# A change to a kernel

A Trainium2 kernel in raw Bass for eight cores. Each change is traced through the code before it is run; then its result is given, and at the end why.

## The inputs

From the reference program:

~~~python
D_MODEL = 2048
BATCH = 16
SEQ = 2048
DEPTH = 1
PLE_DIM = 256
GLA_HEADS = 4
GLA_DK = D_MODEL // 16
GLA_DV = D_MODEL // 8
GLA_RANK = 16
GLA_TAU = 16.0
GLA_CHUNK = 64
SWA_Q_HEADS = 16
SWA_KV_HEADS = 4
SWA_HEAD_DIM = D_MODEL // 32
WINDOW = 128
D_FF = 4 * D_MODEL
EPS = 1e-6
NEG = -1e30
BRANCH_A_WIDTH = GLA_HEADS * GLA_DV
BRANCH_B_WIDTH = SWA_Q_HEADS * SWA_HEAD_DIM
SPLIT_SIZES = [
    GLA_HEADS * GLA_DK,
    GLA_HEADS * GLA_DK,
    GLA_HEADS * GLA_DV,
    GLA_HEADS * GLA_DV,
    GLA_RANK,
    SWA_Q_HEADS * SWA_HEAD_DIM,
    SWA_KV_HEADS * SWA_HEAD_DIM,
    SWA_KV_HEADS * SWA_HEAD_DIM,
    D_MODEL,
    D_MODEL,
]
IN_WIDTH = sum(SPLIT_SIZES)
SPLITS = [int(s) for s in np.cumsum(SPLIT_SIZES)[:-1]]
kernel_name = "hybrid_gla_swa_sink_alibi_block"
def setup_inputs(seed: int = 0) -> dict:
    key = jax.random.key(seed)
    ks = jax.random.split(key, 20)
    f32 = jnp.float32
    def nrm(k, shape, scale):
        return jax.random.normal(k, shape, f32) * scale
    def gain(k, shape):
        return 1.0 + 0.05 * jax.random.normal(k, shape, f32)
    return {
        "x": nrm(ks[0], (BATCH, SEQ, D_MODEL), 1.0),
        "p": nrm(ks[1], (DEPTH, BATCH, SEQ, PLE_DIM), 1.0),
        "norm_mix": gain(ks[2], (DEPTH, D_MODEL)),
        "w_in": nrm(ks[3], (DEPTH, D_MODEL, IN_WIDTH), D_MODEL ** -0.5),
        "w_decay": nrm(ks[4], (DEPTH, GLA_RANK, GLA_HEADS * GLA_DK), GLA_RANK ** -0.5),
        "b_decay": nrm(ks[5], (DEPTH, GLA_HEADS * GLA_DK), 0.1),
        "gla_norm": gain(ks[6], (DEPTH, GLA_DV)),
        "attn_sinks": nrm(ks[7], (DEPTH, SWA_Q_HEADS), 0.5),
        "w_branch_a": nrm(ks[8], (DEPTH, BRANCH_A_WIDTH, D_MODEL), BRANCH_A_WIDTH ** -0.5),
        "w_branch_b": nrm(ks[9], (DEPTH, BRANCH_B_WIDTH, D_MODEL), BRANCH_B_WIDTH ** -0.5),
        "w_out": nrm(ks[10], (DEPTH, D_MODEL, D_MODEL), D_MODEL ** -0.5),
        "norm_mlp": gain(ks[11], (DEPTH, D_MODEL)),
        "w_up": nrm(ks[12], (DEPTH, D_MODEL, D_FF), D_MODEL ** -0.5),
        "w_down": nrm(ks[13], (DEPTH, D_FF, D_MODEL), D_FF ** -0.5),
        "norm_ple": gain(ks[14], (DEPTH, D_MODEL)),
        "w_ple_gate": nrm(ks[15], (DEPTH, D_MODEL, D_MODEL), D_MODEL ** -0.5),
        "w_ple_proj": nrm(ks[16], (DEPTH, PLE_DIM, D_MODEL), PLE_DIM ** -0.5),
        "norm_final": gain(ks[17], (D_MODEL,)),
    }
~~~

## The kernel

This version passes the check below. Parts that the changes do not touch are left out, as marked.

~~~python
import math
import numpy as np
import concourse.bass as bass
import concourse.mybir as mybir
from concourse.bass_utils import run_bass_kernel_spmd
F32 = mybir.dt.float32
I32 = mybir.dt.int32
BF16 = mybir.dt.bfloat16
AF = mybir.ActivationFunctionType
ALU = mybir.AluOpType
AX = mybir.AxisListType
D = 2048
T = 512
EPS = 1e-6
N_CORES = 8
SLOPES = [2.0 ** (-8.0 * (h + 1) / 16.0) for h in range(16)]
INF = float("inf")
C_GAIN, C_SINK, C_GN, C_TRI, C_DIST, C_ID, C_END = 0, 64, 80, 336, 464, 720, 848
A_QT, A_KT, A_VT, A_G2 = 0, 4096, 8192, 16384
A_YAT, A_YBT = 24576, 32768
A_PB0, A_PTB0, A_T = 40960, 45056, 49152
A_ATT_END = 55296
A_XB = 32768
A_STG = A_ATT_END
QUARTER = 1152
NSTG = 5
A_END = A_STG + NSTG * QUARTER * 4
SLAB = 4608
RING = 3
MORE = 2
CONV_TILES = 3
SAME_ENG_WAR = False
def _esz(dt):
    return 2 if dt == BF16 else 4
def _iv(ap):
    pat = ap.ap
    row = pat[0][0]
    off = ap.offset
    lo = off % row if row > 0 else off
    ext = 1
    for s, c in pat[1:]:
        ext += (c - 1) * abs(s)
    e = _esz(ap.dtype)
    name = ap.tensor.name
    if name.startswith("bank"):
        return (name, 0, 2048)
    return (name, lo * e, (lo + ext) * e)
def _fsz(ap):
    n = 1
    for s, c in ap.ap[1:]:
        n *= c
    return n
class _Eng:
    def __init__(self, name, sem):
        self.name = name
        self.sem = sem
        self.count = 0
        self.waited = {}
        self.ops = []
        self.t = 0.0
class Sched:
    def __init__(self, nc):
        self.nc = nc
        self.eng = {}
        for n in ("pe", "act", "dve", "pool", "sp"):
            self.eng[n] = _Eng(n, nc.alloc_semaphore("prog_" + n))
        self.segs = {}
        self.tok_t = {}
        self.dma_t = 0.0
    def _split(self, key, x):
        L = self.segs.setdefault(key, [])
        for i, s in enumerate(L):
            if s[0] < x < s[1]:
                L.insert(i + 1, [x, s[1], s[2], dict(s[3])])
                s[1] = x
                return
    def _cover(self, key, lo, hi):
        self._split(key, lo)
        self._split(key, hi)
        return [s for s in self.segs.setdefault(key, []) if s[0] >= lo and s[1] <= hi]
# ... lines 81 to 96 left out
    def _commit(self, tok, reads, writes):
# ... lines 98 to 102 left out
        for (key, lo, hi) in writes:
            L = self.segs.setdefault(key, [])
# ... lines 105 to 109 left out
    def _fill(self, key, lo, hi, w, rtok):
        L = self.segs.setdefault(key, [])
# ... lines 112 to 124 left out
    def _waits(self, e, toks):
        need = {}
        for (sem, v), kind in toks:
# ... lines 128 to 133 left out
        for sem, v in need.items():
            if e.waited.get(sem, 0) < v:
                e.waited[sem] = v
                out.append((sem, v))
        return out
    def _when(self, e, toks):
        t = 0.0
        for tok, kind in toks:
            x = self.tok_t.get(tok, 0.0)
            if tok[0] is not e.sem:
                x += 0.12
            elif e.name == "pe":
                continue
            if x > t:
                t = x
        return t
    def ready(self, en, reads=(), writes=()):
        e = self.eng[en]
        return self._when(e, self._deps([_iv(a) for a in reads], [_iv(a) for a in writes]))
    def op(self, en, fn, reads=(), writes=(), signal=True, extra=(), cost=0.1):
        e = self.eng[en]
        r = [_iv(a) for a in reads]
        w = [_iv(a) for a in writes]
        toks = self._deps(r, w) + [(t, "w") for t in extra]
        waits = self._waits(e, toks)
        tok = (e.sem, e.count + 1)
        if signal:
            e.count += 1
        e.pending = not signal
        e.t = max(e.t, self._when(e, toks)) + cost
        self.tok_t[tok] = e.t + (0.12 if en == "pe" else 0.0)
        e.ops.append((waits, fn, (e.sem, 1) if signal else None))
        self._commit(tok, r, w)
        return tok
    def dma(self, en, out, in_, dsem, nbytes, sb_reads=(), sb_writes=(), extra=()):
        e = self.eng[en]
        r = [_iv(a) for a in sb_reads]
        w = [_iv(a) for a in sb_writes]
        toks = self._deps(r, w) + [(t, "w") for t in extra]
        if dsem[1] > 0:
            toks.append(((dsem[0], dsem[1]), "w"))
        waits = self._waits(e, toks)
        dsem[1] += 16
        tok = (dsem[0], dsem[1])
        e.t = max(e.t, self._when(e, toks)) + 0.06
        self.dma_t = max(self.dma_t, e.t) + nbytes / 330e3
        self.tok_t[tok] = self.dma_t + 2.0
        kw = {"max_dma_last_dim": 8192} if en == "pool" else {}
        e.ops.append((waits, (lambda g, o=out, i=in_: g.dma_start(out=o, in_=i, **kw)), (dsem[0], 16)))
        self._commit(tok, r, w)
        return tok
    def wait_only(self, en, toks):
        e = self.eng[en]
        waits = self._waits(e, [(t, "w") for t in toks])
        if waits:
            e.ops.append((waits, None, None))
    def emit(self, en, g):
        for waits, fn, inc in self.eng[en].ops:
            for sem, v in waits:
                g.wait_ge(sem, v)
            if fn is None:
                continue
            ins = fn(g)
            if inc is not None:
                ins.then_inc(inc[0], inc[1])
def _slab_plan():
    P = []
    def simple(name, w, c0, kc=16, ncols=256, r0=0):
        P.append((name, [(w, r0, kc, c0, ncols, 0, ncols)]))
    for j in range(2):
        simple("gq%d" % j, "w_in", 256 * j)
    for j in range(2):
        simple("gk%d" % j, "w_in", 512 + 256 * j)
    for j in range(4):
        simple("gv%d" % j, "w_in", 1024 + 256 * j)
    for j in range(4):
        simple("gr%d" % j, "w_in", 2048 + 256 * j)
    for i in range(4):
        pcs = []
        for cc in range(2):
            c = 2 * i + cc
            ha = c if c < 4 else 8 + (c - 4)
            hb = ha + 4
            pcs.append(("w_in", 0, 16, 3088 + 64 * ha, 64, 128 * cc, 256))
            pcs.append(("w_in", 0, 16, 3088 + 64 * hb, 64, 128 * cc + 64, 256))
        P.append(("sq%d" % i, pcs))
    simple("sk", "w_in", 4112)
    simple("sv", "w_in", 4368)
    for br, gcol in (("a", 4624), ("b", 6672)):
        for j in range(4):
            simple("g%s%d" % (br, 2 * j), "w_in", gcol + 512 * j)
            simple("g%s%d" % (br, 2 * j + 1), "w_in", gcol + 512 * j + 256)
            simple("%s%d" % (br, j), "w_branch_" + br, 512 * j, kc=8, ncols=512)
    for j in range(8):
        simple("wo%d" % j, "w_out", 256 * j)
    for q in range(4):
        for j in range(8):
            simple("up%d_%d" % (q, j), "w_up", 2048 * q + 256 * j)
        for j in range(8):
            simple("dn%d_%d" % (q, j), "w_down", 256 * j, r0=16 * q)
    for j in range(8):
        P.append(("pg%d" % j, [("w_ple_gate", 0, 16, 256 * j, 256, 0, 256),
                               ("w_ple_proj", 0, 2, 256 * j, 256, 4096, 256)]))
    return P
def _slab_len(pcs):
    return max(off - off % rl + kc * rl for (_, _, kc, _, _, off, rl) in pcs)
def pack_slabs(w):
    plan = _slab_plan()
    wf = np.zeros((len(plan), 128, SLAB), np.float32)
    for s, (name, pcs) in enumerate(plan):
        for (wn, r0, kc, c0, n, off, rl) in pcs:
            base = off - off % rl
            dv = wf[s][:, base:base + kc * rl].reshape(128, kc, rl)
            src = w[wn].reshape(-1, 128, w[wn].shape[1])
            dv[:, :, off % rl:off % rl + n] = src[r0:r0 + kc, :, c0:c0 + n].transpose(1, 0, 2)
    return wf
nc_sched_holder = []
def build(n_seq=2, seq_len=2048):
    NTOK = n_seq * seq_len
    NT = NTOK // T
    TPS = seq_len // T
    nc = bass.Bass("TRN2", target_bir_lowering=False)
    plan = _slab_plan()
    NS = len(plan)
    slab_n = [_slab_len(p[1]) for p in plan]
    x_d = nc.dram_tensor("x", [NT, 128, 16, T], F32, kind="ExternalInput").ap()
    p_d = nc.dram_tensor("p", [NT, 128, 2, T], F32, kind="ExternalInput").ap()
    cst_d = nc.dram_tensor("cst", [128, C_END], F32, kind="ExternalInput").ap()
    wdx_d = nc.dram_tensor("wdx", [17, 512], F32, kind="ExternalInput").ap()
    wgz_f = nc.dram_tensor("wgz_f", [128, 256], F32, kind="ExternalInput").ap()
    wf = nc.dram_tensor("wf", [NS, 128, SLAB], F32, kind="ExternalInput").ap()
    out_d = nc.dram_tensor("out", [NT, 128, 16, T], F32, kind="ExternalOutput").ap()
    wsc = nc.dram_tensor("wsc", [NS, 128, SLAB], BF16).ap()
    S = Sched(nc)
    pe, act_e, dve_e = S.eng["pe"], S.eng["act"], S.eng["dve"]
    A = nc.alloc_sbuf_tensor
    hT = A("hT", [128, 16, T], F32)
    U = [A("u%d" % i, [128, 16, T], BF16) for i in range(2)]
    ring = A("ring", [128, RING, SLAB], BF16)
    cst = A("cst_sb", [128, C_END], F32)
    smask = A("smask", [128, T], BF16)
    identb = A("identb", [128, 128], BF16)
    onesb = A("onesb", [128, 128], BF16)
    wdec = A("wdec", [32, 512], BF16)
    wgz = A("wgz", [128, 16, 16], BF16)
    Sst = A("Sst", [128, 4, 256], F32)
    Sbf = A("Sbf", [128, 4, 256], BF16)
    pT = A("pT", [128, 2, T], BF16)
    sqf = A("sqf", [128, 2, T], F32)
    acc = A("acc", [128, T], F32)
    accb = A("accb", [128, T], BF16)
    rB = A("rB", [128, 2, T], F32)
    fA = A("fA", [128, 4, T], F32)
    st = A("stats", [128, 256], F32)
    skx = A("skx", [128, 2, 640], BF16)
    svx = A("svx", [128, 5, 256], BF16)
    gzx = A("gzx", [32, T], BF16)
    arena = A("arena", [128, A_END // 2], BF16)
    banks = [nc.alloc_psum_tensor("bank%d" % i, [128, 512], F32) for i in range(8)]
    def view(base, off, nbytes, dt, pat=None, **kw):
        flat = base[:] if len(base.shape) == 2 else base[:].rearrange("p a b -> p (a b)")
        if base.dtype != BF16:
            flat = flat.bitcast(BF16)
        a = flat[:, off // 2:(off + nbytes) // 2]
        if dt != BF16:
            a = a.bitcast(dt)
        if pat:
            a = a.rearrange(pat, **kw)
        return a
    def av(off, nbytes, dt, pat=None, **kw):
        return view(arena, off, nbytes, dt, pat, **kw)
    qT = av(A_QT, 4096, BF16, "p (a b) -> p a b", a=4)
    kT = av(A_KT, 4096, BF16, "p (a b) -> p a b", a=4)
    vt = av(A_VT, 8192, BF16, "p (a b) -> p a b", a=4)
    G2 = av(A_G2, 8192, BF16, "p (a b) -> p a b", a=4)
    yaT = av(A_YAT, 8192, BF16, "p (a b) -> p a b", a=8)
    ybT = av(A_YBT, 8192, BF16, "p (a b) -> p a b", a=8)
    mgT = av(A_VT, 16384, BF16, "p (a b) -> p a b", a=16)
    Tt = [av(A_T + 2048 * i, 2048, F32) for i in range(3)]
    ybn = [av(A_T + 2048 * i, 2048, BF16) for i in range(2)]
    Pb = [av(o, 4096, BF16, "p (a b) -> p a b", a=8) for o in (A_PB0, A_G2)]
    PTb = [av(o, 4096, BF16, "p (a b) -> p a b", a=16) for o in (A_PTB0, A_G2 + 4096)]
    zz1 = av(A_VT, 8192, F32, "p (a b) -> p a b", a=8)
    actb = [av(16384 * i, 16384, BF16, "p (a b) -> p a b", a=16) for i in range(2)]
    xb = av(A_XB, 16384, F32, "p (a b) -> p a b", a=8)
    stg = [av(A_STG + 4 * QUARTER * i, 4 * QUARTER, F32) for i in range(NSTG)]
    ktm = [view(hT, 24576 + 1024 * i, 1024, BF16) for i in range(2)]
    gAT = [view(hT, 26624 + 1024 * i, 1024, BF16, "p (a b) -> p a b", a=4) for i in range(2)]
    yat = [view(hT, 28672 + 2048 * i, 2048, BF16) for i in range(2)]
    sqTs = [view(U[i], 0, 8192, BF16, "p (a b) -> p a b", a=8) for i in range(2)]
    zz0s = [view(U[i], 8192, 8192, F32, "p (a b) -> p a b", a=8) for i in range(2)]
    gains = cst[:, C_GAIN:C_GAIN + 64]
    sinks = cst[:, C_SINK:C_SINK + 16]
    gnb = cst[:, C_GN:C_GN + 256]
    trif = cst[:, C_TRI:C_TRI + 128]
    dist8 = cst[:, C_DIST:C_DIST + 256]
    identf = cst[:, C_ID:C_ID + 128]
    nsink = st[:, 240:256]
    def bcast(ap, n):
        return bass.AP(ap.tensor, ap.offset, [list(ap.ap[0]), [0, n]] + [list(d) for d in ap.ap[1:]])
    def mm(out, lhsT, rhs, start=True, stop=True, signal=True):
        return S.op("pe", lambda g: g.matmul(out, lhsT=lhsT, rhs=rhs, start=start, stop=stop),
                    reads=[lhsT, rhs], writes=[out], signal=signal, cost=max(64, _fsz(rhs)) / 2400.0 + 0.003)
    def tr(out, in_, ident, signal=True):
        return S.op("pe", lambda g: g.transpose(out, in_, ident), reads=[in_, ident], writes=[out], signal=signal,
                    cost=0.06)
    def act(out, in_, func, bias=None, scale=None, accum=None):
        kw = {}
        rd = [in_]
        wr = [out]
        c = (_fsz(in_) + 215) / 1200.0
        if bias is not None:
            kw["bias"] = bias
            if not isinstance(bias, (int, float)):
                rd.append(bias)
                c += 0.09
        if scale is not None:
            kw["scale"] = scale
            if not isinstance(scale, (int, float)):
                rd.append(scale)
                c += 0.09
        if accum is not None:
            kw["accum_out"] = accum
            wr.append(accum)
            c += 0.19
        return S.op("act", lambda g: g.activation(out=out, in_=in_, func=func, **kw), reads=rd, writes=wr, cost=c)
    def copy(eng, out, in_):
        if eng == "act":
            return act(out, in_, AF.Copy)
        n = _fsz(in_)
        if eng == "pool":
            c = n * 1.5e-3 + 0.15
        else:
            c = ((n if in_.tensor.name.startswith("bank") else n / 2) + 150) / 960.0
        return S.op(eng, lambda g: g.tensor_copy(out=out, in_=in_), reads=[in_], writes=[out], cost=c)
    def tt(out, in0, in1, op, eng="dve"):
        n = _fsz(in0)
        c = n * 2.2e-3 + 0.1 if eng == "pool" else (n + 150) / 960.0
        return S.op(eng, lambda g: g.tensor_tensor(out=out, in0=in0, in1=in1, op=op), reads=[in0, in1], writes=[out],
                    cost=c)
    def ts(out, in0, s1, s2, op0, op1=None, eng="dve"):
        rd = [in0] + [s for s in (s1, s2) if s is not None and not isinstance(s, (int, float))]
        c = (_fsz(in0) / 2 + 150) / 960.0
        if op1 is None:
            return S.op(eng, lambda g: g.tensor_scalar(out=out, in0=in0, scalar1=s1, scalar2=None, op0=op0),
                        reads=rd, writes=[out], cost=c)
        return S.op(eng, lambda g: g.tensor_scalar(out=out, in0=in0, scalar1=s1, scalar2=s2, op0=op0, op1=op1),
                    reads=rd, writes=[out], cost=c)
    def stt(out, in0, scalar, in1, op0, op1):
        rd = [in0, in1] + ([] if isinstance(scalar, (int, float)) else [scalar])
        return S.op("dve", lambda g: g.scalar_tensor_tensor(out=out, in0=in0, scalar=scalar, in1=in1, op0=op0, op1=op1),
                    reads=rd, writes=[out], cost=(_fsz(in0) + 160) / 960.0)
    def memset(ap, v, eng="dve"):
        return S.op(eng, lambda g: g.memset(ap, v), writes=[ap], cost=0.5)
    rot = {}
    def rotate(name, items):
        i = rot.get(name, 0)
        rot[name] = i + 1
        return items[i % len(items)]
    def dbank():
        return rotate("d", banks[0:4])
    def abank():
        return rotate("a", banks[4:8])
    def tmp():
        return rotate("f", [fA[:, i, :] for i in range(4)])
    def evac(out, in_):
        copy("act" if act_e.t <= dve_e.t else "dve", out, in_)
    streams = []
    background = []
    def poll():
        for s in list(streams):
            n = 0
            while s in streams and n < 2 and s[1]() <= pe.t + 0.2:
                advance(s)
                n += 1
    def advance(s):
        try:
            s[1] = next(s[0])
        except StopIteration:
            streams.remove(s)
    def spawn(gen):
        s = [gen, lambda: 0.0]
        streams.append(s)
        return s
    def drain(which=None):
        while True:
            live = [s for s in streams if which is None or s in which]
            if not live:
                return
            t, i = min((s[1](), i) for i, s in enumerate(live))
            assert t < INF
            advance(live[i])
    def after(reads=(), writes=(), cond=None):
        return lambda: INF if cond is not None and not cond() else S.ready("pe", reads, writes)
    def bg_step(n=1):
        for _ in range(n):
            while background:
                try:
                    next(background[0])
                    break
                except StopIteration:
                    background.pop(0)
    def sem(name):
        return [nc.alloc_semaphore(name), 0]
    xsem = [sem("xld%d" % i) for i in range(4)]
    osem = [sem("ost%d" % i) for i in range(4)]
    psem = sem("pld")
    S.dma("sp", cst[:], cst_d[:, :], sem("cld"), 128 * C_END * 4, sb_writes=[cst[:]])
    for g in range(4):
        dst = hT[:, 4 * g:4 * g + 4, :]
        S.dma("sp", dst, x_d[0][:, 4 * g:4 * g + 4, :], xsem[g], 1 << 20, sb_writes=[dst])
    S.dma("sp", fA[0:17, 0, :], wdx_d[:, :], sem("cld2"), 34816, sb_writes=[fA[0:17, 0, :]])
    S.dma("pool", wgz[:], wgz_f.rearrange("p (kc c) -> p kc c", kc=16), sem("gzl"), 131072, sb_writes=[wgz[:]])
    memset(onesb[:], 1.0)
    memset(smask[:], 1.0)
    memset(smask[:].rearrange("p (c i) -> p c i", c=4)[:, :, 0:1], 0.0)
    memset(gzx[:], 1.0)
    copy("dve", identb[:], identf)
    ts(nsink, sinks, -1.0, None, ALU.mult)
    rot["f"] = 1
    slots = [ring[:, i, :] for i in range(RING)]
    slots += [av(A_STG + 2 * SLAB * i, 2 * SLAB, BF16) for i in range(MORE)]
    rsem = [sem("ring%d" % i) for i in range(RING + MORE)]
    ssem = [sem("stg%d" % i) for i in range(NSTG)]
    wsem = [sem("wb%d" % i) for i in range(RING)]
    slab_ready = [()] * NS
    convq = []
    ld = {"n": 0, "stg": 0}
    total = NT * NS
    free = list(range(RING))
    more = list(range(RING, RING + MORE))
    slot = {}
    def convert(i, q0, q1, sb):
        dst = slots[slot[i]][:, q0:q1]
        src = stg[sb][:, 0:q1 - q0]
        en = min(("dve", "act", "pool"), key=lambda n: S.eng[n].t + {"dve": 0.75, "act": 1.15, "pool": 1.9}[n])
        copy(en, dst, src)
    def write_back(i):
        s = i % NS
        src = slots[slot[i]][:, 0:slab_n[s]]
        slab_ready[s] = (S.dma("sp", wsc[s][:, 0:slab_n[s]], src, wsem[slot[i]], 256 * slab_n[s], sb_reads=[src]),)
    def issue_slab():
        i = ld["n"]
# ... lines 477 to 480 left out
        if t <= back:
            for q0 in range(0, n, QUARTER):
# ... lines 483 to 486 left out
                if len(convq) >= NSTG:
                    flush_conv(len(convq) - NSTG + 1)
                S.dma("sp", dst, wf[s][:, q0:q1], ssem[sb], 512 * (q1 - q0), sb_writes=[dst])
                convq.append((i, lambda a=(i, q0, q1, sb): convert(*a)))
        else:
            dst = slots[slot[i]][:, 0:n]
            S.dma("sp", dst, wsc[s][:, 0:n], rsem[slot[i]], 256 * n, sb_writes=[dst], extra=slab_ready[s])
    def flush_conv(n):
        while n > 0 and convq:
            convq.pop(0)[1]()
            n -= 1
    use = {"n": 0, "mm": 0}
    def next_slab(expect):
        i = use["n"]
        use["n"] += 1
        assert plan[i % NS][0] == expect, (plan[i % NS][0], expect)
        while convq and convq[0][0] <= i:
            flush_conv(1)
        if i // NS == i % NS % CONV_TILES and NT > i // NS + 1:
            write_back(i)
        if i > 0:
            free.append(slot[i - 1])
        if more and ld["n"] >= CONV_TILES * NS and not convq:
            free.extend(more)
            del more[:]
        while free and ld["n"] < total:
            issue_slab()
        return slots[slot[i]]
    def sl3(sl, kc, n):
        return sl[:, 0:kc * n].rearrange("p (k c) -> p k c", k=kc)
    for _ in range(RING - 1):
        issue_slab()
    later = []
    def flush_later(all_=False, n=None):
        while later and (all_ or (n is not None and later[0][0] <= n) or later[0][1]() <= pe.t - 0.3):
            later.pop(0)[2]()
    def tick():
        use["mm"] += 1
        if use["mm"] % 6 == 0:
            if convq and convq[0][0] <= use["n"]:
                flush_conv(1)
            flush_later()
        if use["mm"] % 4 == 0:
            poll()
    def dense_b(pb, sl, kc, c0, rhs):
        for k in range(kc):
            mm(pb[:, :], lhsT=sl[:, k, c0:c0 + 128], rhs=rhs[:, k, :], start=(k == 0), stop=(k == kc - 1),
               signal=(k == kc - 1))
            tick()
        return pb
    def dense_a(pb, sl, u, m, half):
        for k in range(16):
            mm(pb[:, half * 256:(half + 1) * 256], lhsT=u[:, k, m * 128:(m + 1) * 128], rhs=sl[:, k, :],
               start=(k == 0), stop=(k == 15), signal=(k == 15))
            if k % 2:
                tick()
    def sq_add(k, src, eng="pool"):
        if k == 0:
            act(acc[:], src, AF.Square)
            return
        s = sqf[:, k % 2, :]
        act(s, src, AF.Square)
        tt(accb[:] if k == 15 else acc[:], acc[:], s, ALU.add, eng=eng)
    def rms(r):
        pb = abank()
        mm(pb[:, :], lhsT=onesb[:], rhs=accb[:])
        act(r, pb[:, :], AF.Ln, bias=EPS, scale=1.0 / D)
        act(r, r, AF.Exp, scale=-0.5)
    def gain(n, k):
        return gains[:, 16 * n + k:16 * n + k + 1]
    def mix_norm_bg(t):
        u = U[t % 2]
        for half in range(2):
            for i in range(2):
                dst = xb[:, 4 * i:4 * i + 4, :]
                while S.ready("sp", [], [dst]) > pe.t - 0.3:
                    yield
                c = 8 * half + 4 * i
                S.dma("sp", dst, x_d[t][:, c:c + 4, :], xsem[c // 4], 1 << 20, sb_writes=[dst])
                yield
            for k in range(8):
# ... lines 568 to 574 left out
        for k in range(8):
            stt(u[:, 8 + k, :], xb[:, k, :], gain(0, 8 + k), r, ALU.mult, ALU.mult)
            yield
        for i in range(2):
            dst = xb[:, 4 * i:4 * i + 4, :]
            while S.ready("sp", [], [dst]) > pe.t - 0.3:
                yield
            S.dma("sp", dst, x_d[t][:, 4 * i:4 * i + 4, :], xsem[i], 1 << 20, sb_writes=[dst])
            yield
        for k in range(8):
            stt(u[:, k, :], xb[:, k, :], gain(0, k), r, ALU.mult, ALU.mult)
            yield
    def load_p(t):
        S.dma("pool", pT[:], p_d[t], psem, 1 << 19, sb_writes=[pT[:]])
    def final_norm(t):
        yield after([accb[:]], [])
        r = rB[:, 1, :]
        rms(r)
        for k in (12, 13, 14, 15, 0, 1, 2, 3, 4, 5, 6, 7, 8, 9, 10, 11):
            yield lambda: S.ready("dve", [r, hT[:, k, :]], [])
            stt(hT[:, k, :], hT[:, k, :], gain(3, k), r, ALU.mult, ALU.mult)
            if k % 4 == 3:
                src = hT[:, k - 3:k + 1, :]
                later.append((0, lambda src=src: S.ready("sp", [src]), lambda src=src, k=k: S.dma(
                    "sp", out_d[t][:, k - 3:k + 1, :], src, osem[k // 4], 1 << 20, sb_reads=[src])))
    def decay_gen():
        pz = None
        for h in range(4):
            pz = abank()
            yield after([gzx[:]], [pz[:, :]])
            mm(pz[:, :], lhsT=wdec[0:17, h * 128:(h + 1) * 128], rhs=gzx[0:17, :])
            a, b, c = Tt
            act(a, pz[:, :], AF.Exp, scale=-1.0)
            act(b, a, AF.Ln, bias=1.0)
            yield lambda: S.ready("dve", [b], [c])
            S.op("dve", lambda g: g.tensor_tensor_scan(out=c, data0=smask[:], data1=b, initial=0.0, op0=ALU.mult,
                                                       op1=ALU.add),
                 reads=[smask[:], b], writes=[c], cost=1.2)
            yield lambda: S.ready("act", [c], [a])
            act(a, c, AF.Exp, scale=-1.0 / 16.0)
            act(b, c, AF.Exp, scale=1.0 / 16.0)
            yield lambda: S.ready("dve", [b], [qT])
            stt(qT[:, h, :], qT[:, h, :], 128.0 ** -0.5, a, ALU.mult, ALU.mult)
            tt(kT[:, h, :], kT[:, h, :], b, ALU.mult)
            copy("dve", st[:, 16 * h:16 * h + 4], a.rearrange("p (c i) -> p c i", c=4)[:, :, 127])
        decay_done[0] = True
    decay_done = [False]
    state_done = [0]
    y_done = [0]
    def gla_gen(m):
        tk = slice(m * 128, (m + 1) * 128)
        b = m % 2
        pk = abank()
        pkb = pk[:, 0:256].bitcast(BF16)
        yield after([kT[:, :, tk]], [pk[:, :], ktm[b]], lambda: decay_done[0])
        for h in range(4):
            tr(pkb[:, h * 128:(h + 1) * 128], kT[:, h, tk], identb[:], signal=(h == 3))
        evac(ktm[b], pkb)
        pa = abank()
        yield after([kT[:, :, tk], qT[:, :, tk]], [pa[:, :], gAT[b]])
        for h in range(4):
            mm(pa[:, h * 128:(h + 1) * 128], lhsT=kT[:, h, tk], rhs=qT[:, h, tk], signal=(h == 3))
        tt(gAT[b], pa[:, :].rearrange("p (a b) -> p a b", a=4), bcast(trif, 4), ALU.mult)
        yield after([gAT[b], Sbf[:], vt[:, m, :], ktm[b]], [], lambda: state_done[0] == m)
        po = [abank(), abank()]
        pd = [abank(), abank()]
        yield after([gAT[b], Sbf[:], vt[:, m, :], ktm[b]], [po[0][:, :], po[1][:, :]])
        for h in range(4):
            o = po[h // 2][:, (h % 2) * 256:(h % 2 + 1) * 256]
            mm(o, lhsT=gAT[b][:, h, :], rhs=vt[:, m, h * 256:(h + 1) * 256], start=True, stop=False, signal=False)
            mm(o, lhsT=qT[:, h, tk], rhs=Sbf[:, h, :], start=False, stop=True, signal=(h % 2 == 1))
        for h in range(4):
            mm(pd[h // 2][:, (h % 2) * 256:(h % 2 + 1) * 256], lhsT=ktm[b][:, h * 128:(h + 1) * 128],
               rhs=vt[:, m, h * 256:(h + 1) * 256], signal=(h % 2 == 1))
        for i2 in range(2):
            tt(Sst[:, 2 * i2:2 * i2 + 2, :], Sst[:, 2 * i2:2 * i2 + 2, :],
               pd[i2][:, :].rearrange("p (a b) -> p a b", a=2), ALU.add)
        for h in range(4):
            ts(Sst[:, h, :], Sst[:, h, :], st[:, 16 * h + m:16 * h + m + 1], None, ALU.mult)
        copy("act", Sbf[:], Sst[:])
        state_done[0] = m + 1
        x = st[:, 64:68]
        y = st[:, 68:72]
        w = st[:, 72:76]
        ssq = st[:, 76:80]
        for h in range(4):
            o = po[h // 2][:, (h % 2) * 256:(h % 2 + 1) * 256]
            act(Tt[2][:, 256 * (h % 2):256 * (h % 2) + 256], o, AF.Square, accum=ssq[:, h:h + 1])
        ts(x, ssq, 1.0 / 256.0, EPS, ALU.mult, ALU.add)
        ts(w.bitcast(I32), x.bitcast(I32), 1, None, ALU.logical_shift_right)
        ts(y.bitcast(I32), w.bitcast(I32), -1.0, float(0x5f3759df), ALU.mult, ALU.add)
        for it in range(3):
            s = 0.5 if it == 2 else 1.0
# ... lines 668 to 681 left out
    def swa_gen(u, first, sqT, zz):
# ... lines 683 to 711 left out
        for i2 in range(2):
# ... lines 713 to 717 left out
            for j in range(4):
                jj = 4 * i2 + j
                for hh in halves:
                    cnt += 1
                    tr(ppb[:, (2 * j + hh) * 128:(2 * j + hh + 1) * 128], Pb[b][:, jj, hh * 128:(hh + 1) * 128],
                       identb[:], signal=(cnt == n_tr))
            dst = PTb[b][:, 8 * i2:8 * i2 + 8, :]
            if k0:
                evac(dst.rearrange("p (j h) q -> p j h q", h=2)[:, :, 1, :],
                     ppb.rearrange("p (j h q) -> p j h q", j=4, h=2)[:, :, 1, :])
            else:
                evac(dst, ppb.rearrange("p (a b) -> p a b", a=8))
        tt(st[:, so + 40:so + 48], st[:, so + 24:so + 32], st[:, so + 32:so + 40], ALU.add)
        S.op("dve", lambda g, o=st[:, so + 48:so + 56], i=st[:, so + 40:so + 48]: g.reciprocal(out=o, in_=i),
             reads=[st[:, so + 40:so + 48]], writes=[st[:, so + 48:so + 56]], cost=0.2)
        py = abank()
        yield after([PTb[b]], [py[:, :]], lambda: yb_tr[0] >= m - 1)
        for jj in range(8):
            kv = 2 * kvp + jj // 4
            o = py[:, jj * 64:(jj + 1) * 64]
            for ii, hh in enumerate(halves):
                mm(o, lhsT=PTb[b][:, 2 * jj + hh, :], rhs=svx[:, m + hh, kv * 64:(kv + 1) * 64],
                   start=(ii == 0), stop=(ii == len(halves) - 1), signal=(ii == len(halves) - 1 and jj == 7))
        yb_ = ybn[m % 2]
        tt(yb_[:, 8 * kvp * 64:(8 * kvp + 8) * 64].rearrange("p (a b) -> p a b", a=8),
           py[:, :].rearrange("p (a b) -> p a b", a=8),
           st[:, so + 48:so + 56].unsqueeze(2).broadcast_to([128, 8, 64]), ALU.mult)
        if kvp == 1:
            pt_ = abank()
            ptb = pt_[:, :].bitcast(BF16)
            yield after([yb_], [pt_[:, :]], lambda: yb_half[0] > m)
            for c in range(8):
                tr(ptb[:, c * 128:(c + 1) * 128], yb_[:, c * 128:(c + 1) * 128], identb[:], signal=(c == 7))
            evac(ybT[:, :, tk], ptb.rearrange("p (a b) -> p a b", a=8))
            yb_tr[0] = m + 1
        else:
            yb_half[0] = m + 1
    yb_tr = [0]
    yb_half = [0]
    def chain(gens, width):
        def lane(i):
            for g in gens[i::width]:
                yield from g
        return [spawn(lane(i)) for i in range(width)]
    for k in range(16):
        s = fA[:, 1 + k % 2, :].bitcast(BF16)[:, 0:T]
        act(s, hT[:, k, :], AF.Square)
        mm(banks[7][:, :], lhsT=onesb[:], rhs=s, start=(k == 0), stop=(k == 15))
    act(rB[:, 0, :], banks[7][:, :], AF.Ln, bias=EPS, scale=1.0 / D)
    act(rB[:, 0, :], rB[:, 0, :], AF.Exp, scale=-0.5)
    for k in range(16):
        stt(U[0][:, k, :], hT[:, k, :], gain(0, k), rB[:, 0, :], ALU.mult, ALU.mult)
    copy("dve", wdec[0:17, :], fA[0:17, 0, :])
    for t in range(NT):
        first = (t % TPS == 0)
        u = U[t % 2]
        sqT = sqTs[1 - t % 2]
        zz = [zz0s[1 - t % 2], zz1]
        fin = [spawn(final_norm(t - 1))] if t > 0 else []
        load_p(t)
        if first:
            memset(Sst[:], 0.0)
            memset(Sbf[:], 0.0)
        if t == 0:
            s0 = sl3(next_slab("gq0"), 16, 256)
            s1 = sl3(next_slab("gq1"), 16, 256)
            pbs = [dbank() for _ in range(4)]
            for k in range(16):
                for c in range(4):
                    mm(pbs[c][:, :], lhsT=(s0 if c < 2 else s1)[:, k, 128 * (c % 2):128 * (c % 2) + 128], rhs=u[:, k, :],
                       start=(k == 0), stop=(k == 15), signal=(k == 15))
                    tick()
            for c in range(4):
                evac(qT[:, c, :], pbs[c][:, :])
        else:
            for j in range(2):
                sl = sl3(next_slab("gq%d" % j), 16, 256)
                for c in range(2):
                    evac(qT[:, 2 * j + c, :], dense_b(dbank(), sl, 16, 128 * c, u)[:, :])
        pb = dbank()
        for k in range(16):
            mm(pb[0:16, :], lhsT=wgz[:, k, :], rhs=u[:, k, :], start=(k == 0), stop=(k == 15), signal=(k == 15))
        evac(gzx[0:16, :], pb[0:16, :])
        for j in range(2):
            sl = sl3(next_slab("gk%d" % j), 16, 256)
            for c in range(2):
                evac(kT[:, 2 * j + c, :], dense_b(dbank(), sl, 16, 128 * c, u)[:, :])
        decay_done[0] = False
        state_done[0] = 0
        y_done[0] = 0
        spawn(decay_gen())
        for j in range(4):
            sl = sl3(next_slab("gv%d" % j), 16, 256)
            for mp in range(2):
                pb = dbank()
                for hf in range(2):
                    dense_a(pb, sl, u, 2 * mp + hf, hf)
                evac(vt[:, 2 * mp:2 * mp + 2, 256 * j:256 * (j + 1)], pb[:, :].rearrange("p (a b) -> p a b", a=2))
        for j in range(4):
            sl = sl3(next_slab("gr%d" % j), 16, 256)
            for mp in range(2):
                pb = dbank()
                for hf in range(2):
                    dense_a(pb, sl, u, 2 * mp + hf, hf)
                f = tmp()
                act(f, pb[:, :], AF.Tanh, scale=0.5)
                stt(f, f, 1.0, pb[:, :], ALU.add, ALU.mult)
                tt(G2[:, 2 * mp:2 * mp + 2, 256 * j:256 * (j + 1)], f.rearrange("p (a b) -> p a b", a=2), bcast(gnb, 2),
                   ALU.mult)
        drain(fin)
        flush_later(True)
        gla = chain([gla_gen(m) for m in range(4)], 2)
        if not first:
            copy("dve", skx[:, :, 0:128], skx[:, :, 512:640])
            copy("dve", svx[:, 0, :], svx[:, 4, :])
        for i in range(4):
            sl = sl3(next_slab("sq%d" % i), 16, 256)
            for c in range(2):
                evac(sqT[:, 2 * i + c, :], dense_b(dbank(), sl, 16, 128 * c, u)[:, :])
        sl = sl3(next_slab("sk"), 16, 256)
        for c in range(2):
            evac(skx[:, c, 128:640], dense_b(dbank(), sl, 16, 128 * c, u)[:, :])
        sl = sl3(next_slab("sv"), 16, 256)
        for mp in range(2):
            pb = dbank()
            for hf in range(2):
                dense_a(pb, sl, u, 2 * mp + hf, hf)
            evac(svx[:, 1 + 2 * mp:3 + 2 * mp, :], pb[:, :].rearrange("p (a b) -> p a b", a=2))
        yb_tr[0] = yb_half[0] = 0
        swa = chain([swa_gen(i, first, sqT, zz) for i in range(8)], 2)
        for br in range(2):
            yT = (yaT, ybT)[br]
            for j in range(4):
                gs = []
                for half in range(2):
                    sg = sl3(next_slab("g%s%d" % ("ab"[br], 2 * j + half)), 16, 256)
                    for c in range(2):
                        pg = dense_b(dbank(), sg, 16, 128 * c, u)
                        f = tmp()
                        act(f, pg[:, :], AF.Tanh, scale=0.5)
                        gs.append(f)
                if j == 0:
# ... lines 860 to 873 left out
                                "sp", dst, x_d[t][:, fi - 3:fi + 1, :], xsem[fi // 4], 1 << 20, sb_writes=[dst])))
# ... lines 875 to 886 left out
        for q in range(4):
            ab = actb[q % 2]
            held = []
            def up_out(k, pb):
                f = tmp()
                stt(f, pb[:, :], 0.0, r, ALU.max, ALU.mult)
                act(ab[:, k, :], f, AF.Square)
# ... lines 894 to 906 left out
            for j in range(8):
                sl = sl3(next_slab("dn%d_%d" % (q, j)), 16, 256)
                for c in range(2):
                    f = 2 * j + c
                    pb = dense_b(dbank(), sl, 16, 128 * c, ab)
                    tt(hT[:, f, :], pb[:, :], hT[:, f, :], ALU.add)
                    if q == 3:
                        ts(u[:, f, :], hT[:, f, :], gain(2, f), None, ALU.mult)
                        sq_add(f, hT[:, f, :])
                    else:
# ... lines 917 to 920 left out
        def ple_out(f, pg, pp):
            z = tmp()
            tt(z, pg[:, :], r, ALU.mult)
            act(z, z, AF.Tanh, scale=0.5)
            stt(z, z, 1.0, pp[:, :], ALU.add, ALU.mult)
            stt(hT[:, f, :], z, 0.5, hT[:, f, :], ALU.mult, ALU.add)
            sq_add(f, hT[:, f, :])
        for j in range(8):
# ... lines 929 to 945 left out
    flush_later(True)
    S.wait_only("sp", [(o_[0], o_[1]) for o_ in osem])
    for en in ("pe", "act", "dve", "pool"):
        assert not getattr(S.eng[en], "pending", False), en
    nc_sched_holder.clear()
    nc_sched_holder.append(S)
    with nc.Block() as block:
        @block.sync
        def _(g):
            S.emit("sp", g)
        @block.gpsimd
        def _(g):
            S.emit("pool", g)
        @block.tensor
        def _(g):
            S.emit("pe", g)
        @block.scalar
        def _(g):
            S.emit("act", g)
        @block.vector
        def _(g):
            S.emit("dve", g)
    return nc
def make_consts(norm_mix, norm_mlp, norm_ple, norm_final, attn_sinks, gla_norm):
    c = np.zeros((128, C_END), np.float32)
    for n, g in enumerate((norm_mix, norm_mlp, norm_ple, norm_final)):
        c[:, C_GAIN + 16 * n:C_GAIN + 16 * (n + 1)] = np.asarray(g, np.float32).reshape(16, 128).T
    c[:, C_SINK:C_SINK + 16] = np.asarray(attn_sinks, np.float32).reshape(1, 16)
    c[:, C_GN:C_GN + 256] = np.asarray(gla_norm, np.float32).reshape(1, 256)
    c[:, C_ID:C_ID + 128] = np.eye(128, dtype=np.float32)
    tri = (np.arange(128)[:, None] <= np.arange(128)[None, :]).astype(np.float32)
    c[:, C_TRI:C_TRI + 128] = tri
    i = np.arange(128)[:, None]
    j = np.arange(256)[None, :]
    dist = i + 128 - j
    ok = (dist >= 0) & (dist < 128)
    c[:, C_DIST:C_DIST + 256] = np.where(ok, 8.0 * dist, 1e9).astype(np.float32)
    return c
def to_tiles(a):
    n, d = a.shape
    return np.ascontiguousarray(a.reshape(n // T, T, d // 128, 128).transpose(0, 3, 2, 1))
def from_tiles(a):
    nt, _, kc, _ = a.shape
    return a.transpose(0, 3, 2, 1).reshape(nt * T, kc * 128)
_NC_CACHE = {}
def kernel(x, p, norm_mix, w_in, w_decay, b_decay, gla_norm, attn_sinks, w_branch_a, w_branch_b,
           w_out, norm_mlp, w_up, w_down, norm_ple, w_ple_gate, w_ple_proj, norm_final):
    x = np.asarray(x, np.float32)
    B, SEQ, _ = x.shape
    n_cores = N_CORES
    per = B // n_cores
    key = (per, SEQ)
    if key not in _NC_CACHE:
        _NC_CACHE[key] = build(n_seq=per, seq_len=SEQ)
    nc = _NC_CACHE[key]
    cst = make_consts(np.asarray(norm_mix)[0], np.asarray(norm_mlp)[0], np.asarray(norm_ple)[0],
                      np.asarray(norm_final), np.asarray(attn_sinks)[0], np.asarray(gla_norm)[0])
    wdx = np.concatenate([np.asarray(w_decay, np.float32)[0], np.asarray(b_decay, np.float32)[0][None, :]], axis=0)
    wts = {
        "w_in": np.asarray(w_in, np.float32)[0],
        "w_branch_a": np.asarray(w_branch_a, np.float32)[0],
        "w_branch_b": np.asarray(w_branch_b, np.float32)[0],
        "w_out": np.asarray(w_out, np.float32)[0],
        "w_up": np.asarray(w_up, np.float32)[0],
        "w_down": np.asarray(w_down, np.float32)[0],
        "w_ple_gate": np.asarray(w_ple_gate, np.float32)[0],
        "w_ple_proj": np.asarray(w_ple_proj, np.float32)[0],
    }
    wf = pack_slabs(wts)
    wgz_f = np.ascontiguousarray(wts["w_in"].reshape(16, 128, -1)[:, :, 3072:3088].transpose(1, 0, 2).reshape(128, 256))
    pp = np.asarray(p, np.float32)[0]
    in_maps = []
    for c in range(n_cores):
        in_maps.append({
            "x": to_tiles(x[c * per:(c + 1) * per].reshape(per * SEQ, D)),
            "p": to_tiles(pp[c * per:(c + 1) * per].reshape(per * SEQ, 256)),
            "cst": cst, "wdx": wdx, "wf": wf, "wgz_f": wgz_f})
    res = run_bass_kernel_spmd(nc, in_maps, core_ids=list(range(n_cores)))
    out = np.concatenate([from_tiles(np.asarray(r["out"])).reshape(per, SEQ, D) for r in res.results], axis=0)
    return out.astype(np.float32)
~~~

## The check

Each version is built for the chip and then run in the instruction-level simulator with its race detector on. The run must end, and the outputs must be finite and agree with the reference within bounds. A version can fail by a data race, a semaphore race, a deadlock, NaN or inf, wrong values, a read of memory that it has not written, or a refusal by the build. The simulator fills memory that was never written with NaN and refuses most reads of bytes that still belong to an earlier tile.

## Change 1, to the kernel above

~~~diff
--- before.py
+++ after.py
@@ -15,7 +15,7 @@
 N_CORES = 8
 SLOPES = [2.0 ** (-8.0 * (h + 1) / 16.0) for h in range(16)]
 INF = float("inf")
-C_GAIN, C_SINK, C_GN, C_TRI, C_DIST, C_ID, C_END = 0, 64, 80, 336, 464, 720, 848
+C_GAIN, C_SINK, C_GN, C_TRI, C_DIST, C_ID, C_BD, C_END = 0, 64, 80, 336, 464, 720, 848, 852
 A_QT, A_KT, A_VT, A_G2 = 0, 4096, 8192, 16384
 A_YAT, A_YBT = 24576, 32768
 A_PB0, A_PTB0, A_T = 40960, 45056, 49152
@@ -259,7 +259,7 @@
     x_d = nc.dram_tensor("x", [NT, 128, 16, T], F32, kind="ExternalInput").ap()
     p_d = nc.dram_tensor("p", [NT, 128, 2, T], F32, kind="ExternalInput").ap()
     cst_d = nc.dram_tensor("cst", [128, C_END], F32, kind="ExternalInput").ap()
-    wdx_d = nc.dram_tensor("wdx", [17, 512], F32, kind="ExternalInput").ap()
+    wdx_d = nc.dram_tensor("wdx", [128, 512], F32, kind="ExternalInput").ap()
     wgz_f = nc.dram_tensor("wgz_f", [128, 256], F32, kind="ExternalInput").ap()
     wf = nc.dram_tensor("wf", [NS, 128, SLAB], F32, kind="ExternalInput").ap()
     out_d = nc.dram_tensor("out", [NT, 128, 16, T], F32, kind="ExternalOutput").ap()
@@ -274,8 +274,8 @@
     smask = A("smask", [128, T], BF16)
     identb = A("identb", [128, 128], BF16)
     onesb = A("onesb", [128, 128], BF16)
-    wdec = A("wdec", [32, 512], BF16)
-    wgz = A("wgz", [128, 16, 16], BF16)
+    wdec = A("wdec", [128, 512], BF16)
+    wgz = A("wgz", [128, 16, 32], BF16)
     Sst = A("Sst", [128, 4, 256], F32)
     Sbf = A("Sbf", [128, 4, 256], BF16)
     pT = A("pT", [128, 2, T], BF16)
@@ -287,7 +287,7 @@
     st = A("stats", [128, 256], F32)
     skx = A("skx", [128, 2, 640], BF16)
     svx = A("svx", [128, 5, 256], BF16)
-    gzx = A("gzx", [32, T], BF16)
+    gzx = A("gzx", [128, T], BF16)
     arena = A("arena", [128, A_END // 2], BF16)
     banks = [nc.alloc_psum_tensor("bank%d" % i, [128, 512], F32) for i in range(8)]
     def view(base, off, nbytes, dt, pat=None, **kw):
@@ -329,6 +329,7 @@
     dist8 = cst[:, C_DIST:C_DIST + 256]
     identf = cst[:, C_ID:C_ID + 128]
     nsink = st[:, 240:256]
+    nbd = st[:, 236:240]
     def bcast(ap, n):
         return bass.AP(ap.tensor, ap.offset, [list(ap.ap[0]), [0, n]] + [list(d) for d in ap.ap[1:]])
     def mm(out, lhsT, rhs, start=True, stop=True, signal=True):
@@ -442,12 +443,14 @@
     for g in range(4):
         dst = hT[:, 4 * g:4 * g + 4, :]
         S.dma("sp", dst, x_d[0][:, 4 * g:4 * g + 4, :], xsem[g], 1 << 20, sb_writes=[dst])
-    S.dma("sp", fA[0:17, 0, :], wdx_d[:, :], sem("cld2"), 34816, sb_writes=[fA[0:17, 0, :]])
-    S.dma("pool", wgz[:], wgz_f.rearrange("p (kc c) -> p kc c", kc=16), sem("gzl"), 131072, sb_writes=[wgz[:]])
+    S.dma("sp", fA[:, 0, :], wdx_d[:, :], sem("cld2"), 262144, sb_writes=[fA[:, 0, :]])
+    memset(wgz[:], 0.0)
+    S.dma("pool", wgz[:, :, 0:16], wgz_f.rearrange("p (kc c) -> p kc c", kc=16), sem("gzl"), 131072,
+          sb_writes=[wgz[:]])
     memset(onesb[:], 1.0)
     memset(smask[:], 1.0)
     memset(smask[:].rearrange("p (c i) -> p c i", c=4)[:, :, 0:1], 0.0)
-    memset(gzx[:], 1.0)
+    ts(nbd, cst[:, C_BD:C_BD + 4], -1.0, None, ALU.mult)
     copy("dve", identb[:], identf)
     ts(nsink, sinks, -1.0, None, ALU.mult)
     rot["f"] = 1
@@ -602,9 +605,9 @@
         for h in range(4):
             pz = abank()
             yield after([gzx[:]], [pz[:, :]])
-            mm(pz[:, :], lhsT=wdec[0:17, h * 128:(h + 1) * 128], rhs=gzx[0:17, :])
+            mm(pz[:, :], lhsT=wdec[:, h * 128:(h + 1) * 128], rhs=gzx[:])
             a, b, c = Tt
-            act(a, pz[:, :], AF.Exp, scale=-1.0)
+            act(a, pz[:, :], AF.Exp, bias=nbd[:, h:h + 1], scale=-1.0)
             act(b, a, AF.Ln, bias=1.0)
             yield lambda: S.ready("dve", [b], [c])
             S.op("dve", lambda g: g.tensor_tensor_scan(out=c, data0=smask[:], data1=b, initial=0.0, op0=ALU.mult,
@@ -767,7 +770,7 @@
     act(rB[:, 0, :], rB[:, 0, :], AF.Exp, scale=-0.5)
     for k in range(16):
         stt(U[0][:, k, :], hT[:, k, :], gain(0, k), rB[:, 0, :], ALU.mult, ALU.mult)
-    copy("dve", wdec[0:17, :], fA[0:17, 0, :])
+    copy("dve", wdec[:], fA[:, 0, :])
     for t in range(NT):
         first = (t % TPS == 0)
         u = U[t % 2]
@@ -796,8 +799,9 @@
                     evac(qT[:, 2 * j + c, :], dense_b(dbank(), sl, 16, 128 * c, u)[:, :])
         pb = dbank()
         for k in range(16):
-            mm(pb[0:16, :], lhsT=wgz[:, k, :], rhs=u[:, k, :], start=(k == 0), stop=(k == 15), signal=(k == 15))
-        evac(gzx[0:16, :], pb[0:16, :])
+            q = 32 * (k % 4)
+            mm(pb[q:q + 32, :], lhsT=wgz[:, k, :], rhs=u[:, k, :], start=(k < 4), stop=(k >= 12), signal=(k == 15))
+        evac(gzx[:], pb[:, :])
         for j in range(2):
             sl = sl3(next_slab("gk%d" % j), 16, 256)
             for c in range(2):
@@ -966,13 +970,14 @@
         def _(g):
             S.emit("dve", g)
     return nc
-def make_consts(norm_mix, norm_mlp, norm_ple, norm_final, attn_sinks, gla_norm):
+def make_consts(norm_mix, norm_mlp, norm_ple, norm_final, attn_sinks, gla_norm, b_decay):
     c = np.zeros((128, C_END), np.float32)
     for n, g in enumerate((norm_mix, norm_mlp, norm_ple, norm_final)):
         c[:, C_GAIN + 16 * n:C_GAIN + 16 * (n + 1)] = np.asarray(g, np.float32).reshape(16, 128).T
     c[:, C_SINK:C_SINK + 16] = np.asarray(attn_sinks, np.float32).reshape(1, 16)
     c[:, C_GN:C_GN + 256] = np.asarray(gla_norm, np.float32).reshape(1, 256)
     c[:, C_ID:C_ID + 128] = np.eye(128, dtype=np.float32)
+    c[:, C_BD:C_BD + 4] = np.asarray(b_decay, np.float32).reshape(4, 128).T
     tri = (np.arange(128)[:, None] <= np.arange(128)[None, :]).astype(np.float32)
     c[:, C_TRI:C_TRI + 128] = tri
     i = np.arange(128)[:, None]
@@ -999,8 +1004,10 @@
         _NC_CACHE[key] = build(n_seq=per, seq_len=SEQ)
     nc = _NC_CACHE[key]
     cst = make_consts(np.asarray(norm_mix)[0], np.asarray(norm_mlp)[0], np.asarray(norm_ple)[0],
-                      np.asarray(norm_final), np.asarray(attn_sinks)[0], np.asarray(gla_norm)[0])
-    wdx = np.concatenate([np.asarray(w_decay, np.float32)[0], np.asarray(b_decay, np.float32)[0][None, :]], axis=0)
+                      np.asarray(norm_final), np.asarray(attn_sinks)[0], np.asarray(gla_norm)[0], np.asarray(b_decay)[0])
+    wdx = np.zeros((4, 32, 512), np.float32)
+    wdx[:, 0:16, :] = np.asarray(w_decay, np.float32)[0]
+    wdx = wdx.reshape(128, 512)
     wts = {
         "w_in": np.asarray(w_in, np.float32)[0],
         "w_branch_a": np.asarray(w_branch_a, np.float32)[0],
~~~

### Trace

1. The diff in order.
- Constants: `C_BD` = 720+128 = 848 and `C_END` = 852. `cst` and `cst_d` grow by 4 fp32 columns.
- `wdx_d` goes from [17, 512] to [128, 512].
- `wdec` goes from [32, 512] to [128, 512] bf16, and `wgz` from [128, 16, 16] to [128, 16, 32] bf16.
- `gzx` goes from [32, T] to [128, T] bf16.
- `nbd = st[:, 236:240]` is a new name.
- Startup: the `wdx` load fills all of `fA[:, 0, :]`. `wgz` is cleared on DVE, then a pool DMA fills columns 0:16 of each k. The `gzx` memset goes away, and `ts(nbd, ...)` is added.
- `decay_gen`: the contraction is over 128 rows, and the bias comes through ACT.
- The `wdec` copy covers 128 partitions.
- Projection: 16 matmuls write four 32-partition quadrants of one `dbank()`, and one evacuation copies 128 partitions.
- Host: `make_consts` takes `b_decay`, and `wdx` is four 32-row blocks with 16 rows filled in each.

2. Space. Does the growth fit? A tensor with fewer partitions costs the same bytes on every partition, so `wdec` (1024 B) and `gzx` (1024 B) do not grow. `wgz` goes from 16·16·2 = 512 B to 16·32·2 = 1024 B, and `cst` from 3392 B to 3408 B. Growth is 528 B per partition. The old total per partition:
- `hT` 16·512·4 = 32768; two `U` of 16384 give 32768; running 65536.
- `ring` 3·4608·2 = 27648; 93184.
- `cst` 3392; 96576. `smask` 1024; 97600. `identb` and `onesb` 512; 98112.
- `wdec` 1024; 99136. `wgz` 512; 99648.
- `Sst` 4096; 103744. `Sbf` 2048; 105792. `pT` 2048; 107840.
- `sqf` 4096; 111936. `acc` 2048; 113984. `accb` 1024; 115008.
- `rB` 4096; 119104. `fA` 8192; 127296. `st` 1024; 128320.
- `skx` 2560 and `svx` 2560; 133440. `gzx` 1024; 134464.
- `arena`: `A_END` = 55296 + 5·1152·4 = 55296 + 23040 = 78336; 212800.

3. The limit. The Trainium skill's page on SBUF gives 224 KiB active per partition on trn2, less 16 KiB of DMA-descriptor scratch, so about 208 KiB. Exactly 208 KiB is 212992 B. The old total of 212800 B leaves 192 B, which agrees with the passing version. The new total is 212800 + 512 + 16 = 213328 B, which is 336 B over. Is any tensor removed or aliased to pay for this? No `A(...)` line disappears. `qT`, `Tt`, `ktm` and the rest are views and were not counted, while `nbd` lies inside `st`. Nothing gives back 336 B. Alignment padding or built-in constants could only add to the total. The remaining doubt is whether the scratch is exactly 16 KiB in this builder, since the page writes "≈208". The old figure is consistent with that boundary but does not prove it.

4. `wgz` fill. `memset(wgz[:], 0.0)` on DVE is followed by a pool DMA declared with `sb_writes=[wgz[:]]`. The declared interval is the whole tensor, so `S.dma` takes its dependency from the memset's write through `_deps`. The body of `_deps` is left out. The projection reads `wgz[:, k, :]`, inside both intervals. The DMA casts fp32 to bf16 and is issued from gpsimd, where a cast is allowed. Source and destination are both [128, 16, 16] with unit last step, in 32 B runs, 2048 in all. This is slow but legal.

5. Bias path. `ts(nbd, cst[:, C_BD:C_BD + 4], -1.0, ...)` follows the `cst` load by its declared read. `act(a, pz, AF.Exp, bias=nbd[:, h:h + 1], scale=-1.0)` gives exp(-z - b), the old value with b moved out of the matmul. The host layout `reshape(4, 128).T` puts b[128h + p] at [p, h], matching output partition p of head h. `act` adds the bias to its reads. Could the attention statistics overwrite columns 236:240? Besides `nbd`, the printed lines use `st` at 0..79, at 240..255 (`nsink`) and at `so + 24` to `so + 56`; the lines that set `so` are in the left-out part of `swa_gen`, so that overlap stays undecided.

6. `wdx`. `fA[:, 0, :]` receives 128 × 512 fp32. The startup squares use `fA[:, 1 + k % 2, :]`, slots 1 and 2, and `rot["f"] = 1` keeps the first `tmp()` off slot 0. `copy("dve", wdec[:], fA[:, 0, :])` precedes the tile loop, so slot 0 is intact when copied.

7. Projection. For k = 0, q = 0, start true; k = 1, 2, 3 give q = 32, 64, 96, also start. For k = 4, q = 0, start false; k = 12 to 15 carry stop. Does one start clear another group's bits? The Trainium skill's PSUM page says clearing reaches the bank on the quadrants written, and each output is exactly one quadrant. Quadrant 0 therefore accumulates k = 0, 4, 8, 12 without interference. Output starts 0/32/64/96 with 32 columns are valid column tiles. The page on the tensor engine says column tiles come from the output start. All use the same full row group, so no different row tiles meet in the bank.

8. Completion of the group. Only k = 15 signals, and `evac(gzx[:], pb[:, :])` waits for it through the bank interval. Matmuls complete in program order, packed tiles included, by the tensor-engine page, so k = 12, 13 and 14 are finished when that count arrives.

9. Values and unwritten rows. Columns 16:32 of `wgz` are zero, so rows 16:32 of each quadrant of `pb` are written as zero. All 128 rows of `gzx` are thus written before use, and the removed `memset(gzx[:], 1.0)` is no longer needed for a ones row. `wdec` rows 0:16 of each block hold `w_decay`, so the K = 128 product sums the four partial projections. Each partial is rounded to bf16, an error comparable to the old single rounding.

10. `gzx` reuse. The next tile's evacuation writes an interval that the `decay_gen` matmuls read, both under `gzx`. The write is ordered by the same tracking as before, and the wider partition range does not change the free-dimension interval.

11. Weighing. The arithmetic, the quadrant accumulation and the ordering hold as far as the printed lines show. The unseen `so` is a lesser doubt. The allocation sum is met first and on every schedule: 213328 B against 212992 B, where the old kernel left only 192 B. The forecast is that the build refuses the kernel for lack of SBUF, with the exact reserve of the builder as the main uncertainty.

Verdict before the run: the build refuses it (chance of passing: 17 in 100).

### Result

The version was refused by the build.

~~~text
AssertionError: ran out of SBUF while allocating tensor arena (dt.bfloat16[128, 39168]); need 78336B, have 77824B (base=151520, top=229344)
  line 1004, in kernel: _NC_CACHE[key] = build(n_seq=per, seq_len=SEQ)
  line 291, in build: arena = A("arena", [128, A_END // 2], BF16)
~~~

## Trying a fix

Steps 2 and 3 found this. At `arena`, 78336 B are needed and 77824 B remain between base 151520 and top 229344, so 512 B are missing, the growth of `wgz`. Smaller staging pieces supply them and keep the padded `wgz`.

~~~diff
--- before.py
+++ after.py
@@ -23,5 +23,5 @@
 A_XB = 32768
 A_STG = A_ATT_END
-QUARTER = 1152
+QUARTER = 1024
 NSTG = 5
 A_END = A_STG + NSTG * QUARTER * 4
~~~

`A_END` becomes 55296 + 5·1024·4 = 75776, 2048 B under the 77824 available. The two `MORE` slots need 18432 B of the 20480 B staging area. A 4096-element slab still takes four pieces; a 4608-element one takes five, still within `NSTG`. The left-out staging lines likely follow `QUARTER`. The unseen `so` columns near `nbd` and the quadrant accumulation, now run for the first time, are the remaining risks. Chance of passing: 80 in 100.

The patched version passed the check.

The pass confirms that the smaller staging area leaves room for `arena`; the patched version was not run on a chip. The patch cures the fault: every tensor of the change stays. It gives up piece size, so a 4608-element slab likely takes five loads. "the growth of `wgz`" leaves out `cst`, which also grew. That the left-out staging lines follow `QUARTER` was a guess. `NSTG = 4` would also free enough, but was not run.

## Why change 1 failed

The deciding rule comes from the message: all tensors must fit below the top that the builder allows, and bytes that the code does not show count too. Before the change only a remainder of about 16 B, or 32 B if the allocator pads `cst` to 32 B, protected the `arena` line.

On a chip. The build refuses this version, so no program exists and nothing reaches a chip.

The trace in hindsight. The forecast was right, and by the real cause. Steps 2 and 3 decided it: the sum of 212800 B and the new 213328 B recount correctly.

Step 3 is false in "which is 336 B over": the shortfall is 512 B. It is also false in "leaves 192 B", since the old remainder was far smaller. Both come from taking the limit as 212992 B, while the message and the sum leave 212816 B for the printed tensors. Step 11 repeats the 212992 B and the 192 B. Step 4 is false in a side matter, "in 32 B runs" for both sides: only the bf16 destination has 32 B runs, while 16 fp32 values of the source are 64 B. The verdict does not rest on it.

Steps 4 and 5 rested on the left-out `_deps` and `swa_gen`. The refusal tests neither. The patched version has the same `nbd`, `wgz` and quadrant lines and passed, so the check found no fault from them in that version; the left-out lines themselves stay unread.

To carry over. When a change widens the free dimension of a resident tensor, or adds a tensor, in a kernel whose SBUF is nearly full, add up every allocation in bytes per partition. Allow for the scratch reserve plus the bytes the code does not show (here about 144 B at the base and 32 B at the top), and count growth in partitions as free.
